# A change to a kernel

A Trainium2 kernel in raw Bass. Each change is traced through the code before it is run; then its result is given, and at the end why.

## The inputs

From the reference program:

~~~python
D_MODEL = 1024
BATCH = 1
SEQ = 512
DEPTH = 2
CHUNK = 64
EPS = 1e-6
D_FF = 2816
SSD_HEADS = 8
SSD_HEAD_DIM = 64
SSD_INNER = SSD_HEADS * SSD_HEAD_DIM
SSD_GROUPS = 2
SSD_STATE = 128
SSD_CONV = 4
SSD_XBC = SSD_INNER + 2 * SSD_GROUPS * SSD_STATE
SSD_HPG = SSD_HEADS // SSD_GROUPS
S5_WIDTH = 512
S5_GROUP = 16
S5_GROUPS = S5_WIDTH // S5_GROUP
S5_STATE = 64
ATT_HEADS = 8
ATT_HEAD_DIM = 64
ATT_WIDTH = ATT_HEADS * ATT_HEAD_DIM
LEFT_CHUNKS = 8
BAND_CHUNKS = LEFT_CHUNKS + 1
BAND = BAND_CHUNKS * CHUNK
MAX_REL = 128
POOL_WINDOWS = (2, 4, 8, 16)
POOL_GROUPS = len(POOL_WINDOWS)
POOL_WIDTH = 512
POOL_GROUP = POOL_WIDTH // POOL_GROUPS
POOL_MAX = max(POOL_WINDOWS)
EVEN_IN = SSD_INNER + SSD_XBC + SSD_HEADS + S5_WIDTH
EVEN_OUT = SSD_INNER + S5_WIDTH
ODD_IN = 3 * ATT_WIDTH + POOL_WIDTH
ODD_OUT = ATT_WIDTH + POOL_WIDTH
N_EVEN = (DEPTH + 1) // 2
N_ODD = DEPTH // 2
DEPTH_2 = 1
HEAD_DIM = 64
N_HEADS = 8
DILATED_GROUPS = ((128, 1), (512, 4), (2048, 16))
def setup_inputs(seed=0):
    out = dict(first_inputs(seed))
    for name, value in second_inputs(seed + 1).items():
        if name != "x":
            out[name + "_2"] = value
    return out
def setup_inputs(seed=0):
    import zlib
    import numpy as np
    out = dict(_drawn_inputs(seed))
    spreads = {}
    factors = {'ssd_conv_b': 2.951,
     'ssd_d': 6.791,
     's5_a_re': 64.0,
     's5_b_re': 2.771,
     's5_b_im': 2.811,
     's5_c_re': 2.834,
     's5_c_im': 2.799,
     's5_b_glu': 8.0,
     'attn_q_norm': 8.0,
     'attn_k_norm': 8.0,
     'attn_rel_bias': 8.0,
     'conv_b_2': 8.0,
     'conv_ln_g_2': 8.0,
     'conv_ln_b_2': 31.849,
     'ln1_b_2': 2.768,
     'ln2_b_2': 2.884}
    for name, (base, spread) in spreads.items():
        noise = np.random.default_rng([zlib.crc32(name.encode()), seed]).standard_normal(out[name].shape)
        drawn = base * np.exp(spread * noise) if base else spread * noise
        out[name] = jnp.asarray(drawn.astype(out[name].dtype))
    for name, factor in factors.items():
        out[name] = (out[name] * factor).astype(out[name].dtype)
    return out
~~~

## The kernel

This version passes the check below. Parts that the changes do not touch are left out, as marked.

~~~python
# ... lines 1 to 4 stand in the diff
F32 = mybir.dt.float32
F32R = mybir.dt.float32r
ALU = mybir.AluOpType
ACT = mybir.ActivationFunctionType
AX = mybir.AxisListType
P = 128
S = 512
D = 1024
DC = D // P
# ... lines 14 to 23 left out
NEG = -1e30
# ... lines 25 to 39 left out
class StageSems(ExitStack):
# ... lines 41 to 43 left out
    def enter_context(self, made):
        self.handles.append(super().enter_context(made))
# ... lines 46 to 51 stand in the diff
    return run
class Core:
    def __init__(self, nc, ctx, dram):
        self.nc, self.ctx, self.dram = nc, ctx, dram
        self.n = 0
        self.stage_sems, self.retired, self.clearing = None, [], []
        self.X = self.sb("X", [P, DC, S])
# ... lines 59 to 71 left out
        self.cols = self.sb("cols", [P, dram["cols"].shape[1]])
        self.M8 = self.sb("M8", [P, S5G])
        self.skew = self.sb("skew", [P, 40])
        self.PS = ctx.enter_context(nc.psum_tensor("PS", [P, 8, 512], F32))
        self.raw_in = [self.sem(f"raw_in{j}") for j in range(RAW)]
        self.hi_ready = self.sem("hi_ready")
# ... lines 78 to 83 stand in the diff
        return self.nc.alloc_sbuf_tensor_at(name, shape, dt, offset=at)
    def sem(self, name):
        return (self.stage_sems or self.ctx).enter_context(self.nc.semaphore(self.tag(name)))
    def soft_sem(self, name):
        return self.ctx.enter_context(self.nc.semaphore(self.tag(name)))
    def begin(self):
        for done in self.clearing:
            done.close()
        self.clearing = self.retired
        self.retired = []
        for done in self.clearing:
            for s in done.handles:
                self.nc.gpsimd.sem_clear(s)
        self.stage_sems = StageSems()
# ... lines 98 to 103 stand in the diff
    def plan(self, stage):
        stage.base = self.stages[-1].base + RAW * self.stages[-1].bodies if self.stages else 0
# ... lines 106 to 115 left out
    def load(self, sp, st, further=True):
        first = 1
# ... lines 118 to 142 left out
    def multiply(self, pe, st, bank_free, operand=None, after=0, between=None, chunk_ready=None):
        per = RAW // st.chunks
        def token_unit(i, j):
# ... lines 146 to 148 left out
            for kk in range(2):
                wh, wl = (t[j % SPLIT][:, kk * S:(kk + 1) * S] for t in (self.wh, self.wl))
                k = 2 * j + kk
                for t in range(TT):
# ... lines 153 to 157 left out
                    done = self.nc.tensor.matmul(out, xl[:, k, sel], wh, start=False, stop=k == DC - 1)
# ... lines 159 to 161 left out
        def turn(i, begun=0):
            for j, u in enumerate(st.units):
# ... lines 164 to 175 left out
                for k in range(u.kc):
# ... lines 177 to 183 left out
                    done = self.nc.tensor.matmul(out, wh, xl[:, u.k0 + k, :], start=False, stop=last)
# ... lines 185 to 207 left out
        nxt = self.following(st)
        if nxt is not None:
            self.begin_stage(pe, nxt, chunk_ready, bank_read, summed)
    def begin_stage(self, pe, nxt, chunk_ready, bank_read, summed=None, summed_at=0):
# ... lines 212 to 215 left out
    def begin_unit(self, pe, nxt, j, chunks, bank_read=None, chunk_ready=None, first=True, last=True):
# ... lines 217 to 222 left out
        for n, k in enumerate(chunks):
# ... lines 224 to 231 left out
            done = self.nc.tensor.matmul(out, wh, xl[:, u.k0 + k, :], start=False, stop=stop)
        if last:
            done.then_inc(self.unit_done, 1)
    def wait_units(self, eng, st, i, c, part=None):
        per = RAW // st.chunks
        j = c * per + (per - 1 if part is None else part)
        eng.wait_ge(self.unit_done, SPLIT + st.base + j + 1 + RAW * i)
    def run(self, eng, st, split, read, early=None, unrolled=False, middle=None, middle_at=RAW - 1, ahead=False,
# ... lines 240 to 254 left out
        done = 1
        if ahead:
# ... lines 257 to 268 left out
            done = 2
        elif st.begun and st.chunks == 2 and st.bodies > 1:
# ... lines 271 to 281 left out
            done = 2
# ... lines 283 to 290 left out
        nxt = self.following(st) if follow else None
# ... lines 292 to 310 left out
def feed(co, name, x=None):
# ... lines 312 to 318 left out
def copy_stage(co, st, reads, scaled=False, loads=()):
    nc = co.nc
    name = co.tag("copy")
# ... lines 322 to 328 stand in the diff
            if loads:
# ... lines 330 to 365 left out
class Residual:
    def __init__(self, co, ctx, st, banks, alpha, beta, gain, SQ=None, split=True):
        name = co.tag("res")
        self.co, self.st, self.banks, self.alpha, self.beta, self.gain, self.split = co, st, banks, alpha, beta, gain, split
        self.SQ = SQ or co.sb(f"{name}_sq", [P, 2, 1, S], ctx=ctx)
# ... lines 371 to 376 stand in the diff
                pe.wait_ge(self.bank_free, self.st.banks + DC - RAW + bank - self.banks + 1)
        def summed(pe):
            if self.scale:
                pe.wait_ge(self.added, 2 + DC)
                self.scale.pe(pe)
        self.co.begin_next(pe, self.st, self.parted, bank_read, summed)
    def dve(self, dve, i, c):
        co, v = self.co, self.co.nc.vector
# ... lines 385 to 388 left out
        v.scalar_tensor_tensor(x, a, self.alpha * self.beta, b, ALU.mult, ALU.add).then_inc(self.bank_free, 1)
        if self.split:
            if n > 0:
                self.part(dve, n - 1)
            if n == DC - 1:
                self.part(dve, n)
    def part(self, dve, n):
        co, v = self.co, self.co.nc.vector
        x, hi, lo = co.X[:, n, :], co.Hh[:, n, :].bitcast(F32), co.Hl[:, n, :]
        dve.wait_ge(self.rounded, n + 1)
        if self.gain is None:
            v.tensor_sub(lo, x, hi).then_inc(self.parted, 1)
        else:
            k = self.gain + n
            v.scalar_tensor_tensor(lo, x, co.cols[:, k:k + 1], hi, ALU.mult, ALU.subtract).then_inc(self.parted, 1)
    def act(self, act, i, c):
        co = self.co
        n = self.st.chunks * i + c
        if self.split:
            act.wait_ge(self.bank_free, self.st.banks + n + 1)
            k = self.gain
            scale = 1.0 if k is None else co.cols[:, k + n:k + n + 1]
            co.nc.scalar.activation(co.Hh[:, n, :], co.X[:, n, :], ACT.Copy, scale=scale).then_inc(self.rounded, 1)
        if self.gain is not None:
            act.wait_ge(self.added, n + 1)
            co.nc.scalar.activation(self.SQ[:, c % 2], one(co.X, n), ACT.Square).then_inc(self.squared, 1)
    def pool(self, pool):
        co = self.co
# ... lines 417 to 422 stand in the diff
            for c in range(st.chunks):
                n = st.chunks * i + c
                pool.wait_ge(self.squared, n + 1)
                pool.wait_ge(self.added, n + 2)
                co.nc.gpsimd.tensor_add(co.SS[:].unsqueeze(1), co.SS[:].unsqueeze(1), self.SQ[:, c % 2]).then_inc(self.added, 1)
        with pool.Fori(0, st.bodies) as i:
            turn(i)
class NormedResidual:
# ... lines 431 to 435 left out
    def __init__(self, co, st, banks, alpha, beta, gain, bias, rows, parts=None, by_pool=()):
        assert beta == 1.0
        self.co, self.st, self.banks, self.alpha = co, st, banks, alpha
        self.gain, self.bias, self.parts, self.by_pool = gain, bias, parts, by_pool
        self.KR, self.SQA, self.EB, self.SQ = rows[0], rows[1], rows[4], rows[6:8]
        self.e, self.e2, self.var, self.root, self.rs = (rows[2][:, 4 * k:4 * k + 4] for k in range(5))
        self.spare, self.part_of = rows[2][:, 21:22], rows[3][:, 0:P]
        name = co.tag("nr")
        (self.bank_free, self.known, self.early, self.folded, self.late, self.guessed, self.ahead, self.shifted, self.squared,
         self.gathered, self.summed, self.spread, self.rooted, self.scaled, self.copied, self.centered, self.own,
         self.normed, self.biased, self.rounded, self.parted) = (
            co.sem(f"{name}_{s}") for s in (
                "bank_free", "known", "early", "folded", "late", "guessed", "ahead", "shifted", "squared", "gathered", "summed",
                "spread", "rooted", "scaled", "copied", "centered", "own", "normed", "biased", "rounded", "parted"))
    def updated(self, eng, n):
        eng.wait_ge(self.bank_free, self.st.banks + n + 1)
    def pool(self, pool):
        g, X = self.co.nc.gpsimd, self.co.X
        def add(to, a, b, sem, count):
            if count:
                pool.wait_ge(sem, count)
            g.tensor_add(to, a, b).then_inc(sem, 1)
        def gather(k):
            pool.wait_ge(self.squared, k + 1)
            if k == 1:
                add(self.SQA, self.SQ[0], self.SQ[1], self.gathered, 0)
# ... lines 462 to 467 stand in the diff
        self.updated(pool, 2)
# ... lines 469 to 487 left out
    def pe(self, pe, n):
        if n == 3:
            pe.wait_ge(self.early, 2)
            self.co.nc.tensor.matmul(self.co.PS[:, self.SUM, :], self.co.ones[:], self.co.SS[:], start=True,
                                     stop=True).then_inc(self.summed, 1)
    def pe_tail(self, pe):
        PS, X = self.co.PS, self.co.X
        mm, transpose = self.co.nc.tensor.matmul, self.co.nc.tensor.transpose
        def by_token(src, first=False, last=False):
# ... lines 497 to 500 left out
        def turned(bank, tile):
            for t in range(TT):
                m = transpose(PS[:, bank, t * P:(t + 1) * P], tile(t), self.co.ident)
            m.then_inc(self.summed, 1)
# ... lines 505 to 509 left out
        mm(PS[:, self.SUM, :], self.part_of, X[:, DC - 1, :], start=False, stop=True).then_inc(self.summed, 1)
        pe.wait_ge(self.gathered, DC - 2)
        by_token(self.SQA, first=True)
# ... lines 513 to 525 left out
        co = self.co
# ... lines 527 to 536 left out
        co, v = self.co, self.co.nc.vector
# ... lines 538 to 577 left out
        co = self.co
# ... lines 579 to 608 left out
    def part(self, dve, c):
        co, k = self.co, self.bias + c
        dve.wait_ge(self.rounded, c + 1)
        if c:
            dve.wait_ge(self.parted, c)
        co.nc.vector.scalar_tensor_tensor(self.parts[1][:, c, :], co.X[:, c, :], co.cols[:, k:k + 1],
                                          self.parts[0][:, c, :].bitcast(F32), ALU.add,
                                          ALU.subtract).then_inc(self.parted, 1)
# ... lines 617 to 631 left out
        self.co.nc.scalar.activation(self.root, self.var, ACT.Sqrt, bias=self.co.cols[:, k:k + 1]).then_inc(self.rooted, 1)
    def act_round(self, act, c):
        k = self.bias + c
        act.wait_ge(self.normed, c + 1)
        self.co.nc.scalar.activation(self.parts[0][:, c, :], self.co.X[:, c, :], ACT.Identity,
                                     bias=self.co.cols[:, k:k + 1]).then_inc(self.rounded, 1)
    def add_bias(self, act, c, ready):
        k, x = self.bias + c, self.co.X[:, c, :]
        act.wait_ge(ready, c + 1)
        self.co.nc.scalar.activation(x, x, ACT.Identity, bias=self.co.cols[:, k:k + 1]).then_inc(self.biased, 1)
class Scale:
    def __init__(self, co):
        name = co.tag("scale")
        self.co = co
        self.summed, self.rooted, self.ready = (co.sem(f"{name}_{s}") for s in ("summed", "rooted", "ready"))
    def pe(self, pe):
        co = self.co
        co.nc.tensor.matmul(co.PS[:, 7, :], co.ones[:], co.SS[:], start=True, stop=True).then_inc(self.summed, 1)
    def act(self, act):
        co, k = self.co, self.co.rms_eps
        act.wait_ge(self.summed, 1)
        co.nc.scalar.activation(co.RS[:], co.PS[:, 7, :], ACT.Sqrt, scale=1.0 / D,
                                bias=co.cols[:, k:k + 1]).then_inc(self.rooted, 1)
    def dve(self, dve):
        co = self.co
# ... lines 657 to 662 left out
def ffn(co, up, down, half, alpha, gain, normed=True, split=True, keep=None, cols=None, norm=None):
    nc = co.nc
    assert half == 1.0 or alpha == 1.0
    with ExitStack() as ctx:
# ... lines 667 to 674 left out
        gate_read, banks_free, gated, product, rounded, g_ready = (
            co.sem(f"{name}_{s}") for s in ("gate_read", "banks_free", "gated", "product", "rounded", "g_ready"))
        kept = co.soft_sem(f"{name}_kept") if keep is not None else None
        tables = S5Tables(co, co.sb("s5_extra", [P, 1600], ctx=ctx), cols) if cols else None
        scale = Scale(co) if normed and not up.begun else None
        if norm:
            MR = co.sb(f"{name}_mr", [P, 2, S], ctx=ctx)
            res = NormedResidual(co, down, 4, alpha, half, *norm, [
                UR[:, 0, 0, :], UR[:, 1, 0, :], MR[:, 0, :], MR[:, 1, :], T[:, 0, 0, :], T[:, 1, 0, :], SG[:, 0, 0, :],
                SG[:, 1, 0, :]], by_pool=(3, 4, 5, 6, 7))
# ... lines 685 to 691 stand in the diff
                tables.load(sp)
            co.load(sp, up)
# ... lines 694 to 700 left out
        def _(pe):
            if scale:
                scale.pe(pe)
            co.multiply(pe, up, banks_free, between=(lambda n: tables.pe(pe, n)) if tables else None)
# ... lines 705 to 712 left out
        def _(pool):
            if scale:
                pool.wait_ge(scale.summed, 1)
# ... lines 716 to 724 left out
        def _(act):
            def read(i, c):
# ... lines 727 to 733 left out
                act.wait_ge(*((product, n + 1) if normed else (banks_free, 2 + n + 1)))
# ... lines 735 to 751 left out
        def _(dve):
            dve.sem_inc(banks_free, 2)
            dve.sem_inc(res.bank_free, 2)
            def read(i, c):
                n = 2 * i + c
                if normed:
# ... lines 758 to 760 left out
                    nc.vector.tensor_mul(UR[:, c], one(co.PS, 2 * c + 1), rs1(co)).then_inc(banks_free, 1)
                    dve.wait_ge(gated, n + 1)
                    dve.wait_ge(banks_free, 2 + n + 1)
                    nc.vector.tensor_mul(T[:, c], UR[:, c], SG[:, c]).then_inc(product, 1)
                else:
                    co.wait_units(dve, up, i, c, 1)
                    dve.wait_ge(gated, n + 1)
                    nc.vector.tensor_mul(T[:, c], one(co.PS, 2 * c + 1), SG[:, c]).then_inc(banks_free, 1)
                dve.wait_ge(rounded, n + 1)
# ... lines 770 to 783 left out
            def add(i, c):
                if tables and i == 0 and c == 0:
                    dve.wait_ge(tables.restored, 16)
                res.dve(dve, i, c)
            co.run(dve, down, co.split_lo, add, unrolled=True, middle=(lambda: res.scale.dve(dve)) if res.scale else None)
@stage
def add_stage(co, st, alpha, gain, split=True):
# ... lines 791 to 797 stand in the diff
        @block.tensor
        def _(pe):
# ... lines 800 to 809 left out
        def _(dve):
            dve.sem_inc(res.bank_free, 4)
            co.run(dve, st, co.split_lo, lambda i, c: res.dve(dve, i, c), unrolled=True,
                   middle=(lambda: res.scale.dve(dve)) if res.scale else None, ahead=st.begun)
@stage
def add_and_norm(co, st, alpha, gain, bias, rows):
# ... lines 816 to 822 stand in the diff
        @block.tensor
        def _(pe):
# ... lines 825 to 836 left out
        def _(act):
# ... lines 838 to 848 left out
            for c in range(DC):
                res.act_round(act, c)
                if c in res.POOLED:
                    res.add_bias(act, c, res.rounded)
# ... lines 853 to 856 left out
            co.split_hi(act, nxt, 0, 3)
        @block.vector
        def _(dve):
            dve.sem_inc(res.bank_free, 4)
            for n in range(3):
                res.read(dve, n)
            co.split_lo(dve, st, 1, 0)
            res.dve(dve, 3)
# ... lines 865 to 884 left out
            for c in range(DC):
# ... lines 886 to 888 left out
                if c == 0:
                    res.part(dve, c)
                elif c == 2:
                    res.part(dve, 1)
            for c in range(5, DC):
                res.part(dve, c)
# ... lines 895 to 897 left out
def enter(co, gain):
    nc, d = co.nc, co.dram
    st = co.stages[0]
    with ExitStack() as ctx:
        SQ = co.sb("enter_sq", [P, DC, S], ctx=ctx)
        loaded, rounded, squared, added, parted = (co.sem(f"enter_{s}") for s in (
# ... lines 904 to 910 stand in the diff
            co.load_unit(sp, st, 0, 0)
# ... lines 912 to 922 left out
        def _(pool):
            nc.gpsimd.memset(co.ones[:], 1.0).then_inc(added, 1)
        @block.tensor
        def _(pe):
            pe.sem_inc(co.unit_done, SPLIT)
            def summed(pe):
                pe.wait_ge(added, DC)
                scale.pe(pe)
            co.begin_stage(pe, st, parted, lambda pe, bank: None, summed, 1)
        @block.scalar
        def _(act):
# ... lines 934 to 937 left out
            for c in range(DC):
                act.wait_ge(arrived[c], 16)
                nc.scalar.activation(co.Hh[:, c], co.X[:, c], ACT.Copy,
                                     scale=co.cols[:, gain + c:gain + c + 1]).then_inc(rounded, 1)
# ... lines 942 to 974 left out
class StepSizes:
    def __init__(self, co, DT, AT, W, cols):
        self.co, self.DT, self.AT, self.W, self.cols = co, DT, AT, W, cols
# ... lines 978 to 980 left out
        self.rows = [W[:, n, :] for n in range(6)]
# ... lines 982 to 997 left out
        a.activation(self.rows[1], self.rows[1], ACT.Exp, scale=-1.0).then_inc(self.exped, 1)
# ... lines 999 to 1021 left out
    def finish(self, dve):
        v = self.co.nc.vector
        x, e, q, z, z2, rl = self.rows
# ... lines 1025 to 1032 left out
def even_input(co, stages, U, U8, Z, XB, XC, DT, AT, AC, XDT, CB, W8, cols, loads):
    nc = co.nc
    st_u, st_dt, st_x, st_bc, st_z = stages
    (bank_free, dt_bank_free, u_taken, z_taken, z_active, taken, tapped0, tapped, activated, cols_done, cols_read, x_done,
     x_read, cb_done, diagonal, cb_read, cut_off) = (
        co.sem(f"ein_{s}") for s in ("bank_free", "dt_bank_free", "u_taken", "z_taken", "z_active", "taken", "tapped0",
                                     "tapped", "activated", "cols_done", "cols_read", "x_done", "x_read", "cb_done",
                                     "diagonal", "cb_read", "cut_off"))
    arrived, u_stored, u_in = (co.soft_sem(f"ein_{s}") for s in ("arrived", "u_stored", "u_in"))
    co.toe_zeroed = co.soft_sem("toe_zeroed")
# ... lines 1043 to 1049 stand in the diff
                co.load(sp, st)
        @block.tensor
# ... lines 1052 to 1214 left out
        self.co, self.cols = co, cols
# ... lines 1216 to 1218 left out
        self.SP = EX[:, 0:512].rearrange("p (k g) -> p k g", g=S5G)
        self.rows = [self.SP[:, k, :] for k in range(16)]
# ... lines 1221 to 1231 left out
        (self.loaded, self.b_in, self.c_in, self.kept, self.e_stored, self.f_stored, self.restored) = (
            co.soft_sem(f"s5t_{s}") for s in ("loaded", "b_in", "c_in", "kept", "e_stored", "f_stored", "restored"))
# ... lines 1234 to 1368 left out
    def wrap(self, dve, R, W, last=None):
# ... lines 1370 to 1419 left out
        X, Y = (t.rearrange("p (g i) -> p g i", i=16) for t in (self.T1, self.T2))
# ... lines 1421 to 1459 left out
def states_and_heads(co, U, YL, GD, DRIVE, OUT, TOE, V, AC, XDT, CB, XC, Z, st, PARTS, M, cols):
    nc = co.nc
    d = co.dram
    with ExitStack() as ctx:
# ... lines 1464 to 1466 left out
        nxt = co.following(st)
# ... lines 1468 to 1479 left out
        arrived = [co.sem(f"sh_arrived{q}") for q in range(4)]
        OUT_BANK = (3, 3, 3, 0)
        (cleared, decayed, driven, copied, swapped, first, turned, scanned, swapped_back, backed, out_done,
         evicted, out_turned, squared, own, spread, seg_ready, lower, powered, weighted, y_done, skipped, gated, added, gelued) = (
            co.sem(f"sh_{s}") for s in (
                "cleared", "decayed", "driven", "copied", "swapped", "first", "turned", "scanned",
                "swapped_back", "backed", "out_done", "evicted", "out_turned", "squared", "own", "spread", "seg_ready", "lower", "powered", "weighted",
                "y_done", "skipped", "gated", "added", "gelued"))
        (summed, rooted, inverted, laid, g_rounded, g_parted, normed, rounded, parted, gates, y_gated) = (
# ... lines 1489 to 1495 stand in the diff
            nc.gpsimd.memset(SB[:, :, :, 0:1], 0.0).then_inc(cleared, 1)
# ... lines 1497 to 1500 left out
            pool.dma_start(co.X[:], d["kept"]).then_inc(restored, 16)
            pool.wait_ge(restored, 16)
# ... lines 1503 to 1655 left out
        def _(act):
# ... lines 1657 to 1677 left out
            def power(h):
# ... lines 1679 to 1685 left out
                for t in range(TT - 1):
                    m = nc.scalar.activation(SEG[:, h % 3, OFF[t]:OFF[t] + S - (t + 1) * P],
                                             co.PS[:, 4 + h % 2, (t + 1) * P:], ACT.Exp,
                                             bias=AC[:, 64 + 8 * t + h:65 + 8 * t + h])
# ... lines 1690 to 1719 left out
            def gate(c):
                co.wait_units(act, st, 0, c)
                k = cols["b_glu"] + c
                nc.scalar.activation(T5[:, c, :], co.PS[:, GLU_BANKS[c], :], ACT.Sigmoid,
                                     bias=co.cols[:, k:k + 1]).then_inc(gates, 1)
# ... lines 1725 to 1758 left out
        def _(dve):
# ... lines 1760 to 1831 left out
            def part(c):
                src = XC[:, c, :] if c < 4 else Z[:, c - 4, :]
                dve.wait_ge(rounded, c + 1)
                v.tensor_sub(M[1][:, c, :], src, M[0][:, c, :].bitcast(F32)).then_inc(parted, 1)
# ... lines 1836 to 1864 left out
def to_buffer(co, buf, func=ACT.Copy):
# ... lines 1866 to 1872 left out
    first = feed(co, "ein_u")
# ... lines 1874 to 1876 left out
def even_mixer(co, plan, cols, gain):
# ... lines 1878 to 1880 left out
    with ExitStack() as ctx:
# ... lines 1882 to 1888 left out
        with ExitStack() as inner:
            DTV = co.sb("DTV", [P, S], ctx=inner)
            AT = co.sb("AT", [P, S], ctx=inner)
            AC = co.sb("AC", [P, P], ctx=inner)
# ... lines 1893 to 1898 left out
            with ExitStack() as early:
# ... lines 1900 to 1908 left out
            M = (co.sb_at("even_mh", [P, DC, S], F32R, drive_end - DC * chunks),
                 co.sb_at("even_ml", [P, DC, S], F32R, heads_end - 4 * (TT * S + 2 * TRI)))
            for u in st_out.units:
                u.x = M
            G = (co.sb_at("fin_gh", [P, 4, S], F32R, co.x_end - DC * chunks),
                 co.sb_at("fin_gl", [P, 4, S], F32R, co.x_end - 4 * chunks))
# ... lines 1915 to 1920 stand in the diff
        self.co, self.UU, self.POOLED, self.PB, self.RC = co, UU, POOLED, PB, RC
        self.pooling = co.sem("pooling")
    def pool(self, pool, u_ready):
# ... lines 1924 to 1929 left out
        for g in range(4):
            pool.wait_ge(u_ready, g + 1)
# ... lines 1932 to 1942 left out
def odd_input(co, st, QK, V, UU, windows, cols, loads):
    nc = co.nc
    with ExitStack() as ctx:
# ... lines 1946 to 1948 left out
        arrived = co.soft_sem("oi_arrived")
# ... lines 1950 to 1961 stand in the diff
            windows.pool(pool, u_ready)
        @block.tensor
        def _(pe):
            def total(n):
# ... lines 1966 to 1970 left out
                if 5 <= n <= 12:
# ... lines 1972 to 1975 left out
                    nc.tensor.matmul(co.PS[:, 4 + k % 2, :], co.heads, SQ[:, k % 2, :], start=True,
                                     stop=True).then_inc(summed, 1)
# ... lines 1978 to 1980 left out
        def _(act):
            act.sem_inc(bank_free, RAW)
            def root(k):
                act.wait_ge(summed, k + 1)
# ... lines 1985 to 1988 left out
                nc.scalar.activation(R[:, k % 2, :], co.PS[:, 4 + k % 2, :], ACT.Sqrt, scale=1.0 if of_q else 1.0 / HD,
                                     bias=co.cols[:, e:e + 1]).then_inc(rooted, 1)
            def read(i, c):
                k = RAW * i + c - 5
                if 0 <= k < 8:
                    act.wait_ge(taken, k + 1)
                    if k >= 2:
                        act.wait_ge(summed, k - 1)
# ... lines 1997 to 2007 left out
        def _(dve):
# ... lines 2009 to 2016 left out
            def read(i, c):
                if i == 0:
                    co.wait_units(dve, st, i, c)
                    v.tensor_mul(UU[:, c, :], co.PS[:, c, :], co.RS[:]).then_inc(u_ready, 1)
                    dve.wait_ge(u_ready, c + 1)
# ... lines 2022 to 2039 left out
def chunk_attend(co, QK, V, BIAS, M, POOLED, PW, cols, nxt):
# ... lines 2041 to 2044 left out
    with ExitStack() as ctx:
        SC = co.sb("ca_sc", [P, 3, 2, S], ctx=ctx)
        PT = co.sb("ca_pt", [P, 2, 2, S], ctx=ctx)
        ST = co.sb("ca_st", [P, 3, 4, 2], ctx=ctx)
        T = [co.RS, co.SS]
        (scored, biased, negated, powered, inverted, normed, turned, copied, weighted, out_hi, out_lo, pooled, scaled,
# ... lines 2051 to 2057 stand in the diff
            co.load_second(sp, nxt)
        @block.tensor
# ... lines 2060 to 2123 left out
        def _(act):
            for k in range(n + 3):
# ... lines 2126 to 2132 left out
                if k < n:
                    w = width(k)
                    act.wait_ge(negated, k + 1)
                    for s in range(2):
                        nc.scalar.activation(SC[:, k % 3, s, 0:w], SC[:, k % 3, s, 0:w], ACT.Exp,
                                             bias=ST[:, k % 3, 1, s:s + 1], accum_out=ST[:, k % 3, 2, s:s + 1]).then_inc(powered, 1)
# ... lines 2139 to 2151 left out
        def _(dve):
            v = nc.vector
            for k in range(n + 3):
# ... lines 2155 to 2177 left out
                if k >= n + 1:
# ... lines 2179 to 2185 left out
                    for g in (2 * (k - n - 1), 2 * (k - n - 1) + 1):
                        dve.wait_ge(rounded, g + 1)
                        v.tensor_sub(M[1][:, 4 + g, :], T[g % 2][:], M[0][:, 4 + g, :].bitcast(F32)).then_inc(parted, 1)
                if k >= 4 and (k - 4) % TT == TT - 1 or k == n + 2:
                    c = steps[min(k - 4, n - 1)][0] if k < n + 2 else 3
                    dve.wait_ge(out_hi, c + 1)
                    v.tensor_sub(M[1][:, c, :], co.PS[:, 6 + c % 2, :], M[0][:, c, :].bitcast(F32)).then_inc(out_lo, 1)
# ... lines 2193 to 2195 left out
def window_attend(co, QKV, MASK, PTA, PTB, OH, OL, scale, nxt):
# ... lines 2197 to 2199 left out
    with ExitStack() as ctx:
        SC = co.sb("wa_sc", [P, 3, 2, S], ctx=ctx)
        ST = co.sb("wa_st", [P, 3, 4, 2], ctx=ctx)
# ... lines 2203 to 2209 stand in the diff
        def _(sp):
            co.load_second(sp, nxt)
# ... lines 2212 to 2278 left out
        def _(act):
            for k in range(n + 3):
# ... lines 2281 to 2292 left out
                if k < n:
                    act.wait_ge(negated, k + 1)
                    for s in range(2):
                        nc.scalar.activation(SC[:, k % 3, s, :], SC[:, k % 3, s, :], ACT.Exp, scale=scale,
                                             bias=ST[:, k % 3, 1, s:s + 1], accum_out=ST[:, k % 3, 2, s:s + 1]).then_inc(powered, 1)
# ... lines 2298 to 2337 left out
    st = feed(co, "oin")
    st.tokens = {3: (lambda t: slice(t * P, (t + 1) * P), 0, 0)}
    return st, feed(co, "oout")
def odd_mixer(co, plan, cols, gain):
# ... lines 2342 to 2344 left out
    with ExitStack() as ctx:
# ... lines 2346 to 2350 left out
        with ExitStack() as tmp:
# ... lines 2352 to 2354 left out
            odd_input(co, st_in, QK, V, UU, Windows(co, UU, POOLED, PB, RC), cols, [
                (RC[:], d["counts"].rearrange("p (g t) -> p g t", t=16)), (PW[:], d["pool_w"].rearrange("g i o -> i g o")),
                (BIAS[:], d["bias"].rearrange("p (h m) -> p h m", m=S))])
# ... lines 2358 to 2364 stand in the diff
TAPS = 31
ALPHA = 2 ** 0.25
def mask(MASK, r):
    first, step = 3 - r, WINDOW - 3 + r
    return MASK[:, first:first + 2 * step].rearrange("p (a b) -> p a b", a=2)[:, :, 0:2 * P]
class Convolution:
    def __init__(self, co, U, CV, cols):
        self.co, self.U, self.CV, self.cols = co, U, CV, cols
        self.done = 0
    def begin(self, dve, tapped):
        self.dve, self.tapped = dve, tapped
        for n in range(4):
            k = self.cols["conv2_b"] + n
            self.co.nc.vector.tensor_scalar(self.CV[:, n, :], self.U[:, n, 0:S], 0.0, self.co.cols[:, k:k + 1],
                                            ALU.mult, ALU.add).then_inc(tapped, 1)
    def step(self, count):
        for m in range(self.done, min(self.done + count, 4 * TAPS)):
# ... lines 2382 to 2386 left out
            self.done = m + 1
@stage
def hybrid_input(co, st, QKV, U, A, B, CV, conv, loads):
    nc = co.nc
    with ExitStack() as ctx:
        ROPE = co.sb("ROPE", [P, 2, S], ctx=ctx)
        arrived = co.soft_sem("rope_arrived")
        zeroed, bank_free, opened, gated, taken, cosines, sines, done, tapped = (
            co.sem(f"rope_{s}") for s in ("zeroed", "bank_free", "opened", "gated", "taken", "cosines", "sines", "done",
                                          "tapped"))
# ... lines 2397 to 2403 stand in the diff
            pool.dma_start(ROPE[:], co.dram["rope"].rearrange("p (a s) -> p a s", s=S)).then_inc(arrived, 16)
# ... lines 2405 to 2415 left out
        def _(act):
            act.sem_inc(bank_free, RAW)
            def swap(n):
                c = n % RAW
                if n >= RAW:
                    act.wait_ge(done, n - RAW + 1)
# ... lines 2422 to 2449 left out
        def _(dve):
# ... lines 2451 to 2487 left out
            assert conv.done == 4 * TAPS
def plan_hybrid(co):
    st = {n: feed(co, n) for n in ("hin", "hin_gate")}
    every4 = lambda t: slice(t, None, 4)
    st["hin"].tokens = {8: (lambda t: slice(t * P, (t + 1) * P), 4, 1), 9: (every4, 0, 1), 10: (every4, 4, 1)}
    w = co.dram["hao"]
    st["hao"] = co.plan(Stage(w.shape[0] // RAW, [
        Unit(4, lambda i, j=j: w[bass.ds(RAW * i + j, 1)].rearrange("o p n -> p (o n)"), None, 0, j) for j in range(RAW)
    ], 2, 2))
    st["ho"] = feed(co, "ho")
    return st
@stage
def gates_and_norm(co, st, GT, CV, CH, CL, cols):
    nc = co.nc
    gain, bias, width = cols["conv2_g"], cols["conv2_lb"], 4 * P
    with ExitStack() as ctx:
        SQ = co.sb("gn_sq", [P, 4, S], ctx=ctx)
        MR = co.sb("gn_mr", [P, 2, S], ctx=ctx)
        mean, root = MR[:, 0, :], MR[:, 1, :]
# ... lines 2507 to 2513 stand in the diff
        @block.tensor
        def _(pe):
            def total(j):
                if j == RAW:
# ... lines 2518 to 2520 left out
                    m.then_inc(summed, 1)
# ... lines 2522 to 2527 left out
            m.then_inc(summed, 1)
# ... lines 2529 to 2531 left out
        def _(act):
            act.sem_inc(bank_free, 4)
            def read(i, c):
                n = RAW * i + c
                co.wait_units(act, st, i, c)
                nc.scalar.activation(one(GT, n), one(co.PS, c), ACT.Sigmoid).then_inc(bank_free, 1)
# ... lines 2538 to 2541 left out
                if n == 4:
                    e = co.eps
                    act.wait_ge(summed, 2)
                    nc.scalar.activation(root, co.PS[:, 5, :], ACT.Sqrt, scale=1.0 / width,
                                         bias=co.cols[:, e:e + 1]).then_inc(rooted, 1)
                if n in (8, 9):
                    for k in (2 * n - 16, 2 * n - 15):
                        act.wait_ge(normed, k + 1)
                        nc.scalar.activation(CV[:, k, :], CV[:, k, :], ACT.Silu,
                                             bias=co.cols[:, bias + k:bias + k + 1]).then_inc(biased, 1)
                if n in (10, 11):
                    for k in (2 * n - 20, 2 * n - 19):
                        act.wait_ge(biased, k + 1)
                        nc.scalar.activation(CH[:, k, :], CV[:, k, :], ACT.Copy).then_inc(rounded, 1)
            co.run(act, st, co.split_hi, read, unrolled=True, ahead=True)
        @block.vector
        def _(dve):
            v = nc.vector
            def read(i, c):
                n = RAW * i + c
                if n == 0:
                    dve.wait_ge(summed, 1)
# ... lines 2564 to 2570 left out
                if n == 7:
                    dve.wait_ge(scaled, 1)
                    dve.wait_ge(centered, 4)
                    for k in range(4):
                        v.scalar_tensor_tensor(CV[:, k, :], CV[:, k, :], co.cols[:, gain + k:gain + k + 1], root,
                                               ALU.mult, ALU.mult).then_inc(normed, 1)
                if n in (11, 12):
                    for k in (2 * n - 22, 2 * n - 21):
                        dve.wait_ge(rounded, k + 1)
                        v.tensor_sub(CL[:, k, :], CV[:, k, :], CH[:, k, :].bitcast(F32)).then_inc(parted, 1)
            co.run(dve, st, co.split_lo, read, unrolled=True, ahead=True)
@stage
def merge(co, st, GT, M, nxt):
    nc = co.nc
    with ExitStack() as ctx:
        A = co.sb("merge_a", [P, 2, 1, S], ctx=ctx)
# ... lines 2587 to 2593 stand in the diff
            sp.dma_start(co.X[:], co.dram["kept"]).then_inc(restored, 16)
            co.load_second(sp, nxt)
            sp.wait_ge(restored, 16)
        @block.tensor
        def _(pe):
            def bank_read(pe, bank):
                pe.wait_ge(banks_free, DC + bank // 2 + 1)
            co.multiply(pe, st, banks_free)
            co.begin_next(pe, st, done, bank_read, None)
        @block.scalar
        def _(act):
            def read(i, c):
                act.wait_ge(added, 2 * i + c + 1)
                nc.scalar.activation(one(M[0], 2 * i + c), A[:, c], ACT.Copy).then_inc(rounded, 1)
            co.run(act, st, co.split_hi, read)
        @block.vector
        def _(dve):
            dve.sem_inc(banks_free, 2)
            def read(i, c):
                co.wait_units(dve, st, i, c)
                nc.vector.tensor_mul(A[:, c], one(co.PS, 2 * c), one(GT, 2 * i + c)).then_inc(first, 1)
                nc.vector.tensor_mul(B[:, c], one(co.PS, 2 * c + 1), one(GT, 8 + 2 * i + c)).then_inc(banks_free, 1)
                dve.wait_ge(banks_free, 2 + 2 * i + c + 1)
                nc.vector.tensor_add(A[:, c], A[:, c], B[:, c]).then_inc(added, 1)
                dve.wait_ge(rounded, 2 * i + c + 1)
                nc.vector.tensor_sub(one(M[1], 2 * i + c), A[:, c], one(M[0], 2 * i + c).bitcast(F32)).then_inc(done, 1)
            co.run(dve, st, co.split_lo, read)
def hybrid_mixer(co, st, cols):
    nc = co.nc
    CV = co.X[:, 0:4, :]
    with ExitStack() as ctx:
        OH = co.sb("OH", [P, 4, S], F32R, ctx)
        OL = co.sb("OL", [P, 4, S], F32R, ctx)
        with ExitStack() as inner:
            QKV = co.sb("QKV", [P, 36, S], ctx=inner)
            MASK = co.sb("MASK", [P, MW], ctx=inner)
            with ExitStack() as tmp:
# ... lines 2631 to 2636 left out
        GT = co.sb("GT", [P, 16, S], ctx=ctx)
        CH = co.sb("CH", [P, 4, S], F32R, ctx)
# ... lines 2639 to 2644 stand in the diff
            u.x = M
        merge(co, st["hao"], GT, M, st["ho"])
        add_and_norm(co, st["ho"], ALPHA, cols["ln1_g"], cols["ln1_b"], [GT[:, k, :] for k in range(8)])
def program(nc, dram, cols):
    with ExitStack() as ctx:
        main(Core(nc, ctx, dram), cols)
def main(co, cols):
    co.eps, co.rms_eps = cols["ln_eps"], cols["eps"]
    first = plan_ffn(co, 0)
# ... lines 2654 to 2658 left out
    hybrid = plan_hybrid(co)
    last = plan_ffn(co, 4)
# ... lines 2661 to 2675 stand in the diff
def token_major(w):
    return w.reshape(4, 2, P, S).transpose(0, 2, 1, 3).reshape(4, P, 2 * S)
# ... lines 2678 to 2694 left out
def lay_out(v):
    a, cols, parts = {}, {}, []
    def col(name, m):
        cols[name] = sum(x.shape[1] for x in parts)
# ... lines 2699 to 2740 left out
    bias = b[:, np.clip(at - m + S - P, -P, P) + P]
    bias = np.where((m >= S - 64) & (at < 64), np.float32(NEG), bias)
# ... lines 2743 to 2783 left out
    arrays, cols = lay_out(v)
# ... lines 2785 to 2795 left out
~~~

## The check

Each version is built for the chip and then run in the instruction-level simulator with its race detector on. The run must end, and the outputs must be finite and agree with the reference within bounds. A version can fail by a data race, a semaphore race, a deadlock, NaN or inf, wrong values, a read of memory that it has not written, or a refusal by the build. The simulator fills memory that was never written with NaN and refuses most reads of bytes that still belong to an earlier tile.

## Change 1, to the kernel above

~~~diff
--- before.py
+++ after.py
@@ -1,4 +1,4 @@
-from contextlib import ExitStack
+from contextlib import ExitStack, contextmanager
 import numpy as np
 import concourse.bass as bass
 from concourse import mybir
@@ -46,6 +46,8 @@
         return self.handles[-1]
 def stage(f):
     def run(co, *args, **kwargs):
+        if co.open:
+            return f(co, *args, **kwargs)
         co.begin()
         f(co, *args, **kwargs)
         co.end()
@@ -78,6 +80,7 @@
         self.lo_ready = self.sem("lo_ready")
         self.unit_done = self.sem("unit_done")
         self.stages = []
+        self.open, self.summed_before = None, None
     def sb(self, name, shape, dt=F32, ctx=None):
         return (ctx or self.ctx).enter_context(self.nc.sbuf_tensor(name, shape, dt))
     def sb_at(self, name, shape, dt, at):
@@ -98,6 +101,23 @@
     def end(self):
         self.retired.append(self.stage_sems)
         self.stage_sems = None
+    def join(self):
+        self.begin()
+        self.summed_before = None
+        self.region = ExitStack()
+        self.open = self.region.enter_context(self.nc.Block())
+    def part(self):
+        self.region.close()
+        self.open = None
+        self.end()
+    @contextmanager
+    def block(self):
+        if self.open:
+            yield self.open
+            return
+        self.summed_before = None
+        with self.nc.Block() as own:
+            yield own
     def tag(self, name):
         self.n += 1
         return f"{name}_{self.n}"
@@ -322,7 +342,7 @@
     bank_free = co.sem(f"{name}_bank_free")
     arrived = co.soft_sem(f"{name}_arrived") if loads else None
     scale = Scale(co) if scaled and not st.begun else None
-    with nc.Block() as block:
+    with co.block() as block:
         @block.sync
         def _(sp):
             co.load(sp, st)
@@ -371,6 +391,8 @@
         self.bank_free, self.rounded, self.squared, self.added, self.parted = (
             co.sem(f"{name}_{s}") for s in ("bank_free", "rounded", "squared", "added", "parted"))
         self.scale = Scale(co) if gain is not None and co.following(st) is not None else None
+        self.summed_before = co.summed_before
+        co.summed_before = self.scale.summed if self.scale else None
     def begin_next(self, pe):
         def bank_read(pe, bank):
             if self.banks <= bank:
@@ -417,6 +439,8 @@
         if self.gain is None:
             return
         pool.sem_inc(self.added, 1)
+        if self.summed_before:
+            pool.wait_ge(self.summed_before, 1)
         co.nc.gpsimd.memset(co.SS[:], 0.0).then_inc(self.added, 1)
         st = self.st
         def turn(i):
@@ -462,6 +486,7 @@
             else:
                 add(self.SQA, self.SQA, self.SQ[k % 2], self.gathered, k - 1)
         SSA, SSB = self.co.SS[:], self.co.RS[:]
+        self.co.wait_units(pool, self.st, 0, 0)
         g.memset(self.part_of, 1.0 / D).then_inc(self.known, 1)
         self.updated(pool, 1)
         add(SSA, X[:, 0, :], X[:, 1, :], self.early, 0)
@@ -685,7 +710,7 @@
             out_stored = co.sem(f"{name}_out_stored")
         else:
             res = Residual(co, ctx, down, 4, alpha, half, gain, SQ=SG, split=split)
-        block = ctx.enter_context(nc.Block())
+        block = ctx.enter_context(co.block())
         @block.sync
         def _(sp):
             if tables:
@@ -791,7 +816,7 @@
     nc = co.nc
     with ExitStack() as ctx:
         res = Residual(co, ctx, st, 0, alpha, 1.0, gain, split=split)
-        block = ctx.enter_context(nc.Block())
+        block = ctx.enter_context(co.block())
         @block.sync
         def _(sp):
             co.load(sp, st)
@@ -816,7 +841,7 @@
     nc = co.nc
     nxt = co.following(st)
     res = NormedResidual(co, st, 0, alpha, 1.0, gain, bias, rows, (co.Hh, co.Hl))
-    with nc.Block() as block:
+    with co.block() as block:
         @block.sync
         def _(sp):
             co.load(sp, st)
@@ -904,7 +929,8 @@
             "loaded", "rounded", "squared", "added", "parted"))
         arrived = [co.sem(f"enter_arrived{c}") for c in range(DC)]
         scale = Scale(co)
-        block = ctx.enter_context(nc.Block())
+        co.summed_before = scale.summed
+        block = ctx.enter_context(co.block())
         @block.sync
         def _(sp):
             sp.dma_start(co.cols[:], d["cols"]).then_inc(loaded, 16)
@@ -1043,7 +1069,7 @@
     sizes = StepSizes(co, DT, AT, W8, cols)
     c0, w0, b0 = co.cols, cols["conv_w"], cols["conv_b"]
     X_BANK, CB_BANK = (5, 6, 5, 6), (4, 7, 5, 6)
-    with nc.Block() as block:
+    with co.block() as block:
         @block.sync
         def _(sp):
             for st in stages:
@@ -1489,7 +1515,7 @@
             co.sem(f"fin_{s}") for s in ("summed", "rooted", "inverted", "laid", "g_rounded", "g_parted",
                                          "normed", "rounded", "parted", "gates", "y_gated"))
         restored = co.soft_sem("fin_restored")
-        block = ctx.enter_context(nc.Block())
+        block = ctx.enter_context(co.block())
         @block.gpsimd
         def _(pool):
             nc.gpsimd.memset(DEC[:, :, :, 0:1], 0.0).then_inc(cleared, 1)
@@ -1915,6 +1941,7 @@
             for u, bank in zip(st_glu.units, GLU_BANKS):
                 u.x, u.bank = G, bank
             states_and_heads(co, U, YL, GD, DRIVE, OUT, TOE, DTV[:], AC, XDT, CB, XC, Z, st_glu, G, M, cols)
+            co.join()
             add_stage(co, st_out, 1.0, gain)
 class Windows:
     def __init__(self, co, UU, POOLED, PB, RC):
@@ -1950,12 +1977,13 @@
         bank_free, u_ready, spread, copied, taken, squared, summed, rooted, inverted, normed, stored = (
             co.sem(f"oi_{s}") for s in ("bank_free", "u_ready", "spread", "copied", "taken", "squared", "summed", "rooted",
                                         "inverted", "normed", "stored"))
-        block = ctx.enter_context(nc.Block())
+        block = ctx.enter_context(co.block())
         @block.sync
         def _(sp):
             co.load(sp, st, further=False)
         @block.gpsimd
         def _(pool):
+            pool.wait_ge(u_ready, 1)
             for to, src in loads:
                 pool.dma_start(to, src).then_inc(arrived, 16)
             pool.wait_ge(arrived, 16 * len(loads))
@@ -2051,7 +2079,7 @@
          rounded, parted) = (co.sem(f"ca_{s}") for s in (
             "scored", "biased", "negated", "powered", "inverted", "normed", "turned", "copied", "weighted", "out_hi",
             "out_lo", "pooled", "scaled", "rounded", "parted"))
-        block = ctx.enter_context(nc.Block())
+        block = ctx.enter_context(co.block())
         width = lambda k: (steps[k][1] + 1) * P
         @block.sync
         def _(sp):
@@ -2203,7 +2231,7 @@
         scored, masked, negated, powered, inverted, normed, turned, copied, weighted, out_hi, out_lo = (
             co.sem(f"wa_{s}") for s in ("scored", "masked", "negated", "powered", "inverted", "normed", "turned", "copied",
                                         "weighted", "out_hi", "out_lo"))
-        block = ctx.enter_context(nc.Block())
+        block = ctx.enter_context(co.block())
         back = lambda t, c: t[:, c, :].rearrange("p (q r) -> p r q", r=4)
         out_of = lambda c: co.PS[:, 6 + c % 2, :].rearrange("p (r q) -> p r q", r=4)
         @block.sync
@@ -2358,7 +2386,9 @@
         M = (co.sb("odd_mh", [P, DC, S], F32R, ctx), co.sb("odd_ml", [P, DC, S], F32R, ctx))
         for u in st_out.units:
             u.x = M
+        co.part()
         chunk_attend(co, QK, V, BIAS, M, POOLED, PW, cols, st_out)
+        co.join()
         add_stage(co, st_out, 1.0, gain)
 WINDOW = 2 * P + 4
 MW = 2 * WINDOW
@@ -2397,7 +2427,7 @@
         swapped = [co.sem(f"rope_swapped{c}") for c in range(RAW)]
         cos, sin = (ROPE[:, k:k + 1, :] for k in range(2))
         first_qk, first_v = 2, 8
-        block = ctx.enter_context(nc.Block())
+        block = ctx.enter_context(co.block())
         @block.gpsimd
         def _(pool):
             nc.gpsimd.memset(U[:, :, 0:TAPS - 1], 0.0).then_inc(zeroed, 1)
@@ -2507,7 +2537,7 @@
         (bank_free, summed, meaned, centered, squared, scaled, rooted, normed, biased, rounded, parted) = (
             co.sem(f"gn_{s}") for s in ("bank_free", "summed", "meaned", "centered", "squared", "scaled", "rooted",
                                         "normed", "biased", "rounded", "parted"))
-        block = ctx.enter_context(nc.Block())
+        block = ctx.enter_context(co.block())
         @block.sync
         def _(sp):
             co.load(sp, st)
@@ -2587,7 +2617,7 @@
         B = co.sb("merge_b", [P, 2, 1, S], ctx=ctx)
         banks_free, first, added, rounded, done, restored = (
             co.sem(f"merge_{s}") for s in ("banks_free", "first", "added", "rounded", "done", "restored"))
-        block = ctx.enter_context(nc.Block())
+        block = ctx.enter_context(co.block())
         @block.sync
         def _(sp):
             co.load(sp, st, further=False)
@@ -2639,6 +2669,7 @@
         CL = co.sb("CL", [P, 4, S], F32R, ctx)
         for j, u in enumerate(st["hao"].units):
             u.x = (OH, OL) if j % 2 == 0 else (CH, CL)
+        co.join()
         gates_and_norm(co, st["hin_gate"], GT, CV, CH, CL, cols)
         M = (co.sb("hybrid_mh", [P, DC, S], F32R, ctx), co.sb("hybrid_ml", [P, DC, S], F32R, ctx))
         for u in st["ho"].units:
@@ -2661,15 +2692,19 @@
     for st in (first[0], even[0][0], even[2], second[0], third[0], odd[0], odd[1], fourth[0], hybrid["hin"], hybrid["hin_gate"],
                hybrid["hao"], hybrid["ho"], last[0]):
         st.begun = True
+    co.join()
     enter(co, cols["ffn1_norm0"])
     ffn(co, *first, 0.5, 1.0, cols["mix_norm0"], keep=co.dram["kept"], cols=cols)
+    co.part()
     even_mixer(co, even, cols, cols["ffn2_norm0"])
     ffn(co, *second, 0.5, 1.0, cols["ffn1_norm1"])
     ffn(co, *third, 0.5, 1.0, cols["mix_norm1"])
     odd_mixer(co, odd, cols, cols["ffn2_norm1"])
     ffn(co, *fourth, 0.5, 1.0, None, keep=co.dram["kept"])
+    co.part()
     hybrid_mixer(co, hybrid, cols)
     ffn(co, *last, 1.0, ALPHA, None, normed=False, norm=(cols["ln2_g"], cols["ln2_b"]))
+    co.part()
 def blocked(w):
     k, n = w.shape
     return np.ascontiguousarray(w.reshape(k // P, P, n // P, P).transpose(2, 1, 0, 3).reshape(n // P, P, k))
~~~

### Trace

1. Hunks in order.
- Import `contextmanager`.
- `stage.run`: while `co.open` is set, the body runs without `begin`/`end`.
- `Core`: `open`, `summed_before`, `join`, `part`, `block`. One `nc.Block` and one `StageSems` set can span several stages.
- `copy_stage`, `ffn`, `add_stage`, `add_and_norm`, `enter`, `even_input`, `states_and_heads`, `odd_input`, `chunk_attend`, `window_attend`, `hybrid_input`, `gates_and_norm`, `merge`: `nc.Block()` becomes `co.block()`.
- `Residual`: Pool waits for the previous scale's `summed` before `memset(co.SS)`.
- `NormedResidual.pool`: `wait_units(pool, st, 0, 0)` before `memset(self.part_of)`.
- `odd_input`: Pool waits `u_ready` 1 before its loads.
- `join`/`part` give four regions: enter + first ffn; even add_stage + two ffns + odd_input; odd add_stage + fourth ffn; gates_and_norm + merge + add_and_norm + last ffn.

2. Are begin and end paired? Region 1: `main` joins, then `enter` and `ffn` run under `co.open`, then `part` closes the block and calls `end`. `even_input` and `states_and_heads` each begin alone. `even_mixer` joins before `add_stage`; the part is in `odd_mixer` before `chunk_attend`. `odd_mixer` joins again and `main` parts after the fourth ffn. `hybrid_mixer` joins before `gates_and_norm`, and `main` parts at the end. Every join has one part, and no stage inside a region calls `begin`, so no `sem_clear` falls inside an open block.

3. Can `summed_before` be stale? `join` sets it to None. `enter` then stores `scale.summed`, and the first ffn's `Residual` picks that up. In region 2 the add_stage `Residual` sees None, ffn two sees the add_stage's semaphore, and ffn three sees ffn two's. Each handle is made in the same region. The matmul that reads SS does `.then_inc(self.summed, 1)`, so memset of SS follows that read. The Pool wait cannot cycle: `summed` needs `added` of the earlier stage, which Pool issued earlier in its own stream.

4. Does the `part_of` wait deadlock or miss? In `add_and_norm`, `part_of` is `GT[:, 3, 0:128]`. `merge` reads GT row 3 at i=1, c=1. `wait_units` waits for a ho unit on `unit_done`; that unit multiplies the M chunks, whose last half is written under `.then_inc(done, 1)`, after the GT products. PE needs no Pool work for that unit, judging by the printed lines. The memset is ordered after GT's reads.

5. Do the `odd_input` loads overwrite live ffn data? They wait `u_ready` 1, set by `v.tensor_mul(UU[:, c, :], co.PS[:, c, :], co.RS[:])`. DVE has by then passed ffn three, and RS depends on the sum of all squares, so Pool's reads of the squares are finished. PE has finished the down product too, since this unit comes after it. The loads are safe.

6. PSUM across stages. ffn up uses banks 0 to 3 and down 4 and 5. The next ffn's `dve.sem_inc(banks_free, 2)` now runs with no barrier, but DVE reaches it after all residual updates, which needed every product of the up stage, so banks 0 to 3 have been read. `PS[:, 7]` is written by `Scale.pe` only after `added` reaches 2 + 8, which follows DVE's read of the last down bank. Between gates and merge, ACT reads banks 0 to 3 while DVE hands out `banks_free`; PE's writes to banks 2 and 3 need ACT's split of hao units 2 and 3. The split placement in `run` is left out, so this is not closed by a printed line.

7. SBUF reuse in region 1. `enter_sq` is released and ffn tensors may take its bytes. `SG`, `UR`, `T` are written from the up reads, which need RS and so all of enter's squares. `tables.load(sp)` is issued with no visible wait, but what it touches is left out; nothing is concluded from it.

8. Now `merge`, which is printed whole. SP runs, in order:
`co.load(sp, st, further=False)`,
`sp.dma_start(co.X[:], co.dram["kept"]).then_inc(restored, 16)`,
`co.load_second(sp, nxt)`,
`sp.wait_ge(restored, 16)`.
First question: does the DMA overwrite `CV = co.X[:, 0:4, :]` while gates still reads it? The DMA follows the loads of hao's later units, which should need raw slots emptied by ACT and DVE splits. DVE comes to those after `v.tensor_sub(CL[:, k, :], CV[:, k, :], ...)`. That order looks sound, though the load's waits are left out.

9. Second question: who waits for the DMA before X is read? `restored` is a local of `merge`. PE there runs `multiply` and `begin_next`; ACT waits `added`; DVE waits units, `banks_free` and `rounded`. Only SP waits `restored`. Formerly the end of merge's block passed SP's wait on to every engine. Now DVE goes directly into `add_and_norm`:
`dve.sem_inc(res.bank_free, 4)`, then `for n in range(3): res.read(dve, n)`, then `co.split_lo(dve, st, 1, 0)`.
`NormedResidual` works in place on X: Pool sums `X[:, 0, :], X[:, 1, :]` after `updated`, and alpha scales the residual. The body of `read` is left out, but an update of chunk n has to read old `X[:, n, :]`.

10. Could that read be ordered through a weight load? After SP's wait come only `add_and_norm`'s own loads. ho is marked `begun`, so its first units are begun in merge by `co.begin_next(pe, st, done, bank_read, None)`; their weights come from loads issued before the wait. The n=0 read needs only ho unit 0 (chunks of one unit each, bank 0). Its chain is raw load, split, PE matmuls on M, `unit_done`: no link leads to `restored`. The first DVE step certainly needing a later load is `split_lo(dve, st, 1, 0)`, after three reads.

11. Does the shared SP queue order it? The X transfer may be issued before the unit-1 load on the same queue. The Trainium skill's DMA page says completion is not FIFO per issuing engine, and only the full semaphore count shows that data landed. The n=0 read needs only ho unit 0's weight load, which is issued before the X transfer, so that load's completion proves nothing about the 2 MiB of X. In practice X probably lands long before ho unit 0 ends, so values could be right while the race detector still finds no order between DMA write and DVE read.

12. Weighing. Pairing, SS, `part_of` and the odd loads hold. The fault that stands is the unordered pair on `co.X` between merge's restoring DMA and `add_and_norm`'s first residual reads. It could vanish only if a left-out line carries a wait. The hidden table loads in region 1 are a second possible race. The forecast is a data race, with moderate confidence.

Verdict before the run: it fails with a data race (chance of passing: 42 in 100).

### Result

The version failed with a data race.

~~~text
RaceCondition: Single-core race (core 0)
READ(X) without proper synchronization with prior op WRITE(X) that updates merge_restored_264 to 16, but this READ only waited on merge_restored_264 >= 0 since its last clear or decrement (4 increments before that are not counted). The prior op is SDMA packets on HWDGE queue of SP (qSPDynamicHW) engines 0,1,2,3,4,5,6,7,8,9,10,11,12,13,14,15 (#402 on engine 0).
Prior Instruction I-13718 :  SP DMACopy out=[dt.float32@X_set:[[4096, 128], [1, 4096]]] in=[dt.float32@kept_x_set:[[4096, 128], [1, 4096]]] queue=qSPDynamicHW mode=Copy oob_is_err=True cce_op=AluOpType.bypass single_packet=False ant_dge_precooked=True  update:S[merge_restored_264]+=16
Current Instruction I-14556 : DVE TensorScalarPtr wait:S[unit_done_7]>=375 out=[dt.float32@X_set:[[4096, 128], [1, 512]]] in=[dt.float32@X_set:[[4096, 128], [1, 512]], 1.189207115002721, dt.float32@PS_set:[[4096, 128], [1, 512]]] op0=AluOpType.mult reverse0=False op1=AluOpType.add reverse1=False apply_transpose=False is_tensor_scalar_addr=False is_scalar_tensor_tensor=True is_tensor_tensor_scan=False negate_second_output=False  update:S[nr_265_bank_free_266]++1
~~~

## Trying a fix

Steps 8 to 11 found this. I-13718 is the DMA from `kept` into `co.X`; I-14556 is the first residual update on DVE, with `merge_restored_264` awaited only at 0. DVE must wait for 16 once its merge work ends; the other engines reach X through its `bank_free`.

~~~diff
--- before.py
+++ after.py
@@ -2649,4 +2649,5 @@
                 nc.vector.tensor_sub(one(M[1], 2 * i + c), A[:, c], one(M[0], 2 * i + c).bitcast(F32)).then_inc(done, 1)
             co.run(dve, st, co.split_lo, read)
+            dve.wait_ge(restored, 16)
 def hybrid_mixer(co, st, cols):
     nc = co.nc
~~~

DVE now passes the full count before any residual read of X, and Pool's sums follow through `updated`. The wait stands after DVE's last merge split, so SP can still issue the DMA and no cycle appears. No memory or semaphore is added. The remaining risk is a fault hidden behind this one, between `add_and_norm` and the last ffn, where row scratch in GT is released and the biased X is read without a barrier. Chance of passing: 72 in 100.

The patched version passed the check.

The run confirms that DVE's wait for 16 ends the race and that no second fault shows in this check; the patched version was not run on a chip. The patch cures the fault. The cause's "the other engines reach X through its `bank_free`" and the forecast's "no cycle appears" rest partly on left-out lines; the passing run bears both out in the simulator. The wait also holds back `dve.sem_inc(res.bank_free, 4)`; by the printed lines, a wait directly after that line in `add_and_norm` would do, with `restored` passed in.

## Why change 1 failed

Before the change each stage had its own `nc.Block()`, and the end of merge's block carried SP's wait to every engine.

The deciding rule comes from the Trainium skill's DMA page: only the full semaphore count means that the data has landed, and completion is not FIFO per issuing engine. No wait of DVE led back to that count, so nothing guaranteed on a chip that DVE would read the restored X. How often a stale read would occur was not measured.

The trace in hindsight. Steps 9 and 10 decided it, and they hold.

Step 3 is wrong in one detail: in `enter`, Pool raises `added` once, by `memset(co.ones[:], 1.0)`, while PE waits for `DC`, so Pool did not issue the other seven counts; they come from left-out lines. Recounted: in `Residual`, `added` does reach 1 + 1 + 8 = 10, the count `2 + DC`; GT row 3 is read in `merge` at i=1, c=1; X is 128 × 4096 × 4 bytes = 2 MiB.

Steps 6, 7, 8 and 10 rest partly on left-out bodies of `run`, `load`, `load_second`, `read` and the table loads, and step 11's "probably lands long before" is a guess. The patched version keeps the gates-to-merge banks of step 6 and the table loads of step 7, and the simulator found no race in either; that is not a run on a chip.

To carry over. When separate blocks are merged into one, list each wait that a single engine performed for the others, above all on a DMA into a shared buffer, and check that each engine which next reads or writes the buffer waits for the full count, or for a signal that is given only after such a wait.
